# A change to a kernel

A Trainium2 kernel in Tile for eight cores. Each change is traced through the code before it is run; then its result is given, and at the end why.

## The inputs

From the reference program:

~~~python
D_MODEL = 1024
BATCH = 1
SEQ = 2048
DEPTH = 1
SSM_WIDTH = 512
SSM_GROUP = 16
SSM_GROUPS = SSM_WIDTH // SSM_GROUP
SSM_STATE = 64
ATT_HEADS = 8
ATT_HEAD_DIM = 64
ATT_WIDTH = ATT_HEADS * ATT_HEAD_DIM
KV_LATENT = 128
IDX_HEADS = 4
IDX_HEAD_DIM = 64
TOPK_MAX = 256
Q_BLOCK = 128
FFN_HIDDEN = ((-(-8 * D_MODEL // 3) + 255) // 256) * 256
IN_SIZES = (SSM_WIDTH, ATT_WIDTH, KV_LATENT, IDX_HEADS * IDX_HEAD_DIM, IDX_HEAD_DIM, IDX_HEADS, D_MODEL, D_MODEL)
D_IN = sum(IN_SIZES)
EPS = 1e-6
kernel_name = "hybrid_s5_dsa_swiglu_adaln"
~~~

The reference program's inputs, by name, type and shape, before any split over the cores:

~~~text
x: bfloat16 [1, 2048, 1024]
c: bfloat16 [1, 1024]
w_mod: bfloat16 [1, 1024, 6144]
b_mod: bfloat16 [1, 6144]
norm1_g: bfloat16 [1, 1024]
w_in: bfloat16 [1, 1024, 3524]
ssm_a_re: bfloat16 [1, 32, 64]
ssm_a_im: bfloat16 [1, 32, 64]
ssm_log_dt: bfloat16 [1, 32]
ssm_b_re: bfloat16 [1, 32, 64, 16]
ssm_b_im: bfloat16 [1, 32, 64, 16]
ssm_c_re: bfloat16 [1, 32, 16, 64]
ssm_c_im: bfloat16 [1, 32, 16, 64]
ssm_d: bfloat16 [1, 512]
w_ssm_glu: bfloat16 [1, 512, 2048]
b_ssm_glu: bfloat16 [1, 2048]
kv_norm_g: bfloat16 [1, 128]
idx_k_norm_g: bfloat16 [1, 64]
w_uk: bfloat16 [1, 128, 8, 64]
w_uv: bfloat16 [1, 128, 8, 64]
w_attn_proj: bfloat16 [1, 512, 1024]
w_out: bfloat16 [1, 1024, 1024]
norm2_g: bfloat16 [1, 1024]
w_ffn_gate: bfloat16 [1, 1024, 2816]
w_ffn_up: bfloat16 [1, 1024, 2816]
w_ffn_down: bfloat16 [1, 2816, 1024]
final_g: bfloat16 [1024]
~~~

## The kernel

This version passes the check below. Parts that the changes do not touch are left out, as marked.

~~~python
import math
import numpy as np
import concourse.bass as bass
from concourse import mybir
from concourse.replica_groups import PhysicalAddress, get_dma_mask_from_physical, logical_to_physical_core_id
F32 = mybir.dt.float32
BF16 = mybir.dt.bfloat16
F16 = mybir.dt.float16
ACT = mybir.ActivationFunctionType
OP = mybir.AluOpType
AX = mybir.AxisListType
CORES = ("core_a", "core_b", "hbm")
GROUPS = [list(range(8))]
# ... lines 14 to 17 left out
D, HID, TOPK = 1024, 2816, 256
C_XS, C_Q, C_IX, C_GA = 0, 512, 1024, 1476
N_IX = 452
SPAN = 2.0 ** 13
ACC = 2.0 ** -14
DELTA = SPAN * 2.0 ** -31
QS = 256.0
NEG_S = -3.0 * SPAN
# ... lines 26 to 37 left out
def kernel(tc, ins, outs):
    nc = tc.nc
    out = outs[0]
    vec, act, pool, pe, sp = nc.vector, nc.scalar, nc.gpsimd, nc.tensor, nc.sync
    import contextlib
    st = contextlib.ExitStack()
    with st:
        cst = st.enter_context(tc.sbuf_pool(name="cst", bufs=1))
# ... lines 46 to 53 left out
            return phase.enter_context(tc.sbuf_pool(name=name, bufs=1, reuse_waits="tile"))
        er = newpool("er")
        ps = st.enter_context(tc.psum_pool(name="ps", bufs=4))
        pl = st.enter_context(tc.psum_pool(name="pl", bufs=2))
        def T(shape, dt, name, p=cst, **kw):
            return p.tile(list(shape), dt, name=name, **kw)
        def mmps(name="mm"):
            return ps.tile([128, 512], F32, name=name, tag="mm")
        def allgather(dst, src, stream=None):
            with tc.collective(replica_groups=GROUPS, shared_outs=[dst], sems=1, stream=stream) as cc:
                (r,) = cc.sems
                n = len(src.shape) - 1
                f = " ".join("abcd"[:n])
                inc = cc.remote_dma_broadcast_einops(dst, src, remote_sem=r, repeat=f"R p {f} -> S p R {f}")
                cc.wait_inc(r, inc, acquire=[dst])
        def alltoall(dst, src, stream=None):
            with tc.collective(replica_groups=GROUPS, shared_outs=[dst], sems=1, stream=stream) as cc:
                (r,) = cc.sems
                inc = cc.remote_dma_broadcast_einops(
                    dst, src, remote_sem=r, rearrange="R (S c) f -> S (R c) f", sizes={"S": 8, "R": 8})
                cc.wait_inc(r, inc, acquire=[dst])
        ET = mybir.EngineType
        start = contextlib.ExitStack()
        start.enter_context(tc.manual_schedule(engines={ET.PE, ET.Activation, ET.DVE, ET.Pool, ET.SP}))
        crw = T([8, 128], BF16, "crw")
        sp.dma_start(crw[:], ins["c"][0].rearrange("(k p) -> k p", p=128))
        pid = sp.partition_id()
        lvals = nc.inline_tensor(np.repeat(np.arange(8, dtype=np.float32)[:, None], 128, 1).reshape(8, 128, 1))
        lval = T([128, 1], F32, "lval")
        sp.dma_start(lval[:], lvals[bass.ds(pid, 1)].rearrange("o p f -> (o p) f"))
        wmod = T([128, 8, 768], BF16, "wmod", er, tag="w0")
        wmv = ins["w_mod"][0].rearrange("(k p) n -> p k n", p=128)
        sp.dma_start(wmod[:, 0:4], wmv[:, 0:4])
        act.dma_start(wmod[:, 4:8], wmv[:, 4:8])
        x_sb = T([128, 2, D], BF16, "x_sb", big)
        xv = ins["x"][0].rearrange("(t j l) d -> l j t d", l=8, j=128)
        sp.dma_start(x_sb[:], xv[bass.ds(pid, 1)].rearrange("o j t d -> (o j) t d"))
        def wview(name, c0=None, c1=None):
            v = ins[name][0]
            if c0 is not None:
                v = v[:, c0:c1]
            return v.rearrange("(k p) n -> p k n", p=128)
        wix = T([128, 8, N_IX], BF16, "wix", er)
        idf = T([128, 128], F32, "idf")
        pool.memset(idf[:], 0.0)
        pool.affine_select(out=idf[:], in_=idf[:], compare_op=OP.not_equal, fill=1.0, base=0,
                           pattern=[[-1, 128]], channel_multiplier=1)
        mhalf = T([128, 8], F32, "mhalf")
        pool.memset(mhalf[:], -0.5)
        ddB = T([128, 8, 256], F32, "ddB", er)
        pool.iota(ddB[:], pattern=[[1, 8], [8, 256]], base=-1024, channel_multiplier=-8,
                  allow_small_or_imprecise_dtypes=True)
        rows = T([46, 128], BF16, "rows")
        pool.dma_start(rows[24:30, :], ins["b_mod"][0].rearrange("(k p) -> k p", p=128))
        pool.dma_start(rows[8:16, :], ins["norm1_g"][0].rearrange("(k p) -> k p", p=128))
        pool.dma_start(rows[16:24, :], ins["norm2_g"][0].rearrange("(k p) -> k p", p=128))
        pool.dma_start(rows[30:46, :], ins["b_ssm_glu"][0].rearrange("(k p) -> k p", p=128))
        pool.dma_start(rows[0:8, :], ins["final_g"].rearrange("(k p) -> k p", p=128))
        def bcast(ap_1d, n, name):
            t = T([128, n], BF16, name)
            pool.dma_start(t[:], ap_1d.unsqueeze(0).broadcast_to([128, n]))
# ... lines 115 to 120 stand in the diff
            v = ins[name][0].rearrange("(g s) " + pat + " -> s g " + pat, s=8)
            return v[bass.ds(pid, 1)].rearrange("o g " + pat + " -> (o g) " + pat)
        rws = T([12, 128], BF16, "rws")
        crow = T([64, 2, 2, 64], BF16, "crow")
        br = T([128, 4, 16], BF16, "br")
        bi = T([128, 4, 16], BF16, "bi")
        ldt = T([128, 4], BF16, "ldt")
        ldv = ins["ssm_log_dt"][0].rearrange("(g s) -> s g", s=8)[bass.ds(pid, 1)]
        sp.dma_start(ldt[:], ldv.broadcast_to([128, 4]))
        dre = mine("ssm_a_re", "p").unsqueeze(1).broadcast_to([4, 2, 64])
        dim_ = mine("ssm_a_im", "p").unsqueeze(1).broadcast_to([4, 2, 64])
        sp.dma_start(rws[0:4, :].rearrange("g (h p) -> g h p", h=2), dre)
        sp.dma_start(rws[4:8, :].rearrange("g (h p) -> g h p", h=2), dim_)
        dv = ins["ssm_d"][0].rearrange("(g s c) -> s g c", s=8, c=16)[bass.ds(pid, 1)].rearrange("o g c -> (o g) c")
        sp.dma_start(rws[8:12, :].rearrange("g (l c) -> g l c", l=8), dv.unsqueeze(1).broadcast_to([4, 8, 16]))
        for h in range(2):
            for bt, nm in ((br, "ssm_b_re"), (bi, "ssm_b_im")):
                sp.dma_start(bt[64 * h:64 * h + 64], mine(nm, "p c").rearrange("g p c -> p g c"))
        for i, nm in enumerate(("ssm_c_re", "ssm_c_im")):
            for g in range(4):
                sp.dma_start(crow[16 * g:16 * g + 16, i, 0, :], mine(nm, "c p")[g])
        idb = T([128, 128], BF16, "idb")
        vec.tensor_copy(idb[:], idf[:])
        ones_f = T([128, 128], F32, "ones_f")
        vec.memset(ones_f[:], 1.0)
        idh = T([128, 128], F16, "idh")
        vec.tensor_copy(idh[:], idf[:])
        ones_h = T([128, 128], F16, "ones_h")
        vec.memset(ones_h[:], 1.0)
        def rsqrt_pool(dst, src, w):
            pool.tensor_tensor(out=dst, in0=src, in1=mhalf[:, 0:w], op=OP.pow)
        tp = ps.tile([128, 512], BF16, name="tp", tag="mm")
        pe.transpose(tp[:, 0:8], crw[:, :], idb[0:8, 0:8])
        condf = T([128, 8], F32, "condf")
        act.activation(condf[:], tp[:, 0:8], ACT.Silu)
        cond2 = T([128, 8, 2], BF16, "cond2")
        vec.tensor_copy(cond2[:, :, 0], condf[:])
        vec.tensor_tensor(out=cond2[:, :, 1], in0=condf[:], in1=cond2[:, :, 0], op=OP.subtract)
        accA = T([128, 8, 128], F32, "accA", big)
        accB = T([128, 8, 256], F32, "accB", big, tag="accB")
        lvA = T([128, 1], F32, "lvA")
        vec.tensor_scalar(lvA[:], lval[:], -1024.0, None, op0=OP.add)
        ddd = T([128, 8, 128], F32, "ddd", er)
        dd2 = T([128, 8, 256], F32, "dd2", er)
        act.activation(dd2[:], ddB[:], ACT.Copy, scale=-DELTA * ACC)
        for acc, n, lv in ((accA, 128, lvA), (accB, 256, lval)):
            vec.tensor_scalar(acc[:], ddB[:, :, 0:n], lv[:, 0:1], NEG_S * ACC, op0=OP.is_gt, op1=OP.mult)
            if n == 128:
                vec.tensor_scalar(ddd[:], ddB[:, :, 0:n], 1024.0, -DELTA * ACC, op0=OP.add, op1=OP.mult)
                vec.tensor_tensor(out=acc[:], in0=acc[:], in1=ddd[:], op=OP.add)
        pms = []
        for kh in range(2):
            pm = pl.tile([128, 1024], F32, name="pm", tag="pb")
            for i in range(6):
                for k in range(4 * kh, 4 * kh + 4):
                    pe.matmul(pm[:, 2 * i:2 * i + 2], lhsT=wmod[:, k, 128 * i:128 * i + 128], rhs=cond2[:, k, :],
                              start=(k % 4 == 0), stop=(k % 4 == 3))
            pms.append(pm[:, 0:12].rearrange("p (i t) -> p i t", t=2))
        tp2 = ps.tile([128, 512], BF16, name="tp2", tag="mm")
        pe.transpose(tp2[:, 0:46], rows[:, :], idb[0:46, 0:46])
        mod6 = T([128, 6], F32, "mod6")
        m6 = T([128, 2, 6, 2], F32, "m6")
        vec.tensor_copy(m6[:, 0], pms[0])
        pvec = T([128, 46], F32, "pvec")
        vec.tensor_copy(pvec[:], tp2[:, 0:46])
        fg = pvec[:, 0:8]
        vec.tensor_tensor(out=m6[:, 1], in0=m6[:, 0], in1=pms[1], op=OP.add)
        vec.tensor_tensor(out=mod6[:], in0=m6[:, 1, :, 0], in1=pvec[:, 24:30], op=OP.add)
        vec.tensor_tensor(out=mod6[:], in0=mod6[:], in1=m6[:, 1, :, 1], op=OP.add)
        mod = T([128, 8, 6], F32, "mod")
        allgather(mod[:], mod6[:])
        actc = T([128, 3], F32, "actc")
        vec.memset(actc[:, 2:3], -MAGIC)
        vec.memset(actc[:, 0:1], 0.25)
        vec.memset(actc[:, 1:2], MAGIC)
        cuts = (2.0 * TOPK - 1024 - 1.5, TOPK - 0.5)
        edges = (-7.5 * DELTA, 2048.5 * DELTA)
        nedge = T([128, 2], F32, "nedge")
        cut4, edge4 = T([128, 4], F32, "cut4"), T([128, 4], F32, "edge4")
        for e in range(2):
            vec.memset(edge4[:, 2 * e:2 * e + 2], edges[e])
            for t in range(2):
# ... lines 203 to 227 stand in the diff
        xn = T([128, 2, D], F32, "xn", er)
        for t in range(2):
            act.activation(sq[t][:], x_sb[:, t, :], ACT.Square, accum_out=ssv[:, t:t + 1])
            vec.tensor_scalar(ssv[:, t:t + 1], ssv[:, t:t + 1], 1.0 / D, EPS, op0=OP.mult, op1=OP.add)
            rsqrt_pool(rs1[:, t:t + 1], ssv[:, t:t + 1], 1)
# ... lines 233 to 242 stand in the diff
        shift1, scale1, gate1 = modf[:, 0:8], modf[:, 8:16], modf[:, 16:24]
# ... lines 244 to 249 stand in the diff
        ul = T([128, 8, 256], BF16, "ul", er)
        pts_ = [pl.tile([128, 1024], F32, name="pix", tag="pb") for _ in range(2)]
        trs = {}
        def xtrans(t):
            for k in range(8):
                if t == 0 and k % 2 == 0:
                    tx = mmps("tx")
                    trs[k], trs[k + 1] = tx[:, 0:256], tx[:, 256:512]
                pe.transpose(trs[k][:, 128 * t:128 * t + 128], xn[:, t, 128 * k:128 * k + 128], idf[:])
        def proj(k):
            for t in range(2):
                for i, u in enumerate((uh, ul)):
                    pe.matmul(pts_[t][:, 0:N_IX], lhsT=u[:, k, 128 * t:128 * t + 128], rhs=wix[:, k, :],
                              start=(k == 0 and i == 0), stop=(k == 7 and i == 1))
        svec = T([128, 12], F32, "svec")
        svt = pts_[1][:, 512:524]
        xtrans(0)
        pe.matmul(svt, lhsT=rws[:, :], rhs=idb[0:12, 0:12], start=True, stop=True)
        xtrans(1)
        act.copy(svec[:], svt)
        trg = pt_("trg", (128, 4, 4, NP))
        are, aim = svec[:, 0:4], svec[:, 4:8]
        ar = pt_("ar", p=er)
        ptt(ar[:], are, dtv[:], OP.mult)
        tau = pt_("tau", p=er)
        ptt(tau[:], aim, dtv[:], OP.mult)
        pts(tau[:], tau[:], 1.0 / TWO_PI, None, OP.mult)
        rnd = pt_("rnd", p=er)
        pts(rnd[:], tau[:], MAGIC, MAGIC, OP.add, OP.subtract)
        ptt(tau[:], tau[:], rnd[:], OP.subtract)
        t8 = pt_("t8")
        pts(t8[:], tau[:], 8.0, None, OP.mult)
        pts(rnd[:], t8[:], MAGIC, MAGIC, OP.add, OP.subtract)
        ptt(t8[:], t8[:], rnd[:], OP.subtract)
        ang = pt_("ang", (128, 4, 4, NP), p=er)
        mg = pt_("mg", (128, 2, 4, NP))
        def outer(o, v, w):
            ptt(o, v.unsqueeze(1).broadcast_to([128, 4, NP]), w.unsqueeze(2).broadcast_to([128, 4, NP]), OP.mult)
        outer(ang[:, 0], nir[:], tau[:])
        outer(ang[:, 2], ni9[:], tau[:])
        for kd in (0, 2):
            pts(ang[:, kd], ang[:, kd], phi[:, kd // 2:kd // 2 + 1], None, OP.add)
        outer(mg[:, 0], nir[:], ar[:])
        outer(mg[:, 1], ni9[:], ar[:])
        for kd in (0, 2):
            pool.tensor_copy(ang[:, kd + 1], ang[:, kd])
            pts(ang[:, kd], ang[:, kd], 0.25, None, OP.add)
        angf = ang[:].rearrange("p a g n -> p (a g n)")
        rnd2 = pt_("rnd2", (128, 16 * NP), p=er)
        pts(rnd2[:], angf, MAGIC, MAGIC, OP.add, OP.subtract)
        ptt(angf, angf, rnd2[:], OP.subtract)
        lb = pt_("lb", (128, 2, 4))
        lba = pt_("lba", (128, 2, 4), p=er)
        pts(lba[:, 1], tau[:], 0.0, None, OP.add)
        pts(lba[:, 0], tau[:], 0.25, None, OP.add)
        lbr = pt_("lbr", (128, 2, 4), p=er)
        pts(lbr[:], lba[:], MAGIC, MAGIC, OP.add, OP.subtract)
        ptt(lba[:], lba[:], lbr[:], OP.subtract)
        pool.tensor_copy(crow[:, :, 1, :], crow[:, :, 0, :])
        for k in range(8):
            ut = T([128, 256], F32, "ut", wk, tag="w", bufs=11)
            act.activation(ut[:], trs[k], ACT.Identity, scale=a1[:, k:k + 1], bias=shift1[:, k:k + 1])
            vec.tensor_copy(uh[:, k, :], ut[:])
            vec.tensor_tensor(out=ul[:, k, :], in0=ut[:], in1=uh[:, k, :], op=OP.subtract)
            proj(k)
            if k == 3:
                wxs = wtile("wxs", [128, 8, 512], wview("w_in", C_XS, C_XS + 512), uh[:, 3, 0:1])
                wq = wtile("wq", [128, 8, 512], wview("w_in", C_Q, C_Q + 512), uh[:, 3, 0:1])
                wuk = T([128, 512], BF16, "wuk", big)
                sp.dma_start(wuk[:], ins["w_uk"][0].rearrange("c h d -> c (h d)"))
                wuv = T([128, 512], BF16, "wuv", big)
                sp.dma_start(wuv[:], ins["w_uv"][0].rearrange("c h d -> c (h d)"))
        act.activation(mg[:], mg[:], ACT.Exp)
        act.activation(trg[:].rearrange("p a g n -> p (a g n)"), angf, ACT.Sin, scale=TWO_PI)
        act.activation(lb[:], lba[:], ACT.Sin, scale=TWO_PI)
        vec.tensor_tensor(out=accB[:], in0=accB[:], in1=dd2[:], op=OP.add)
        xst = T([128, 4, 256], BF16, "xst", big, tag="xst")
        pxs = []
        def xs_proj(gp, g2):
            if g2 == 0:
                pxs.append(mmps("px"))
            g = 2 * gp + g2
            for k in range(8):
                pe.matmul(pxs[gp][:, 256 * g2:256 * g2 + 256], lhsT=wxs[:, k, 128 * g:128 * g + 128], rhs=uh[:, k, :], start=(k == 0), stop=(k == 7))
        def xs_copy(gp):
            act.copy(xst[:, 2 * gp:2 * gp + 2, :].rearrange("p a b -> p (a b)"), pxs[gp][:])
        xs_proj(0, 0)
        xs_proj(0, 1)
        kts = T([128, 256], F16, "kts", er)
        kvs = T([128, 512], F16, "kvs", er)
        stk, stc = T([128, 2], F32, "stk"), T([128, 2], F32, "stc")
        rk_, rc_ = T([128, 2], F32, "rk_"), T([128, 2], F32, "rc_")
        jq = T([128, 192], BF16, "jq")
        s8 = T([128, 2, 4], F32, "s8")
        r8 = T([128, 2, 4], F32, "r8")
        for t in range(2):
# ... lines 346 to 365 stand in the diff
        for t in range(2):
            act.activation(jq[:, 0:128], pts_[t][:, 0:128], ACT.Square, scale=128.0 ** -0.5, accum_out=stc[:, t:t + 1])
        KT = T([128, 8, 256], F16, "KT", big, tag="KT")
        allgather(KT[:], kts[:])
        inv_norm(1)
        vec.tensor_scalar(stc[:], stc[:], EPS, None, op0=OP.add)
        rsqrt_pool(rc_[:], stc[:], 2)
        xs_proj(1, 0)
        qhl = T([128, 2, 4, 256], F16, "qhl", big, tag="qhl")
        qhT, qlT = qhl[:, 0], qhl[:, 1]
        qls = []
        def q_ops(t):
            qn = T([128, 4, 64], F32, "qn", sml)
            qh = T([128, 4, 2, 64], F16, "qh", sml)
            qnb = qn[:].unsqueeze(2).broadcast_to([128, 4, 2, 64])
            qlo = T([128, 4, 2, 64], F16, "qlo", sml)
            qls.append(qlo)
            def tr(src, dst):
                th = ps.tile([128, 512], F16, name="thq", tag="mm")
                for h in range(4):
                    pe.transpose(th[:, 128 * h:128 * h + 128], src[:, h].rearrange("p a b -> p (a b)"), idh[:])
                return lambda: act.copy(dst[:, :, 128 * t:128 * t + 128], th[:].rearrange("p (h q) -> p h q", h=4))
# ... lines 388 to 394 stand in the diff
        wa = T([128, 2, 4], F32, "wa", sml)
        wsum = T([128, 2], F32, "wsum", sml)
        wn = T([128, 2, 4], F32, "wn", sml)
        lo = T([128, 2], F32, "lo", sml)
        qa[0]()
        qa[1]()
        qa[3]()()
        qa[2]()
        vec.tensor_tensor(out=wa[:], in0=s8[:], in1=r8[:], op=OP.mult)
        qb[0]()
        for t in range(2):
# ... lines 406 to 413 stand in the diff
        act.copy(kvs[:, 0:256], cth[:, 0:256])
        kv = T([128, 8, 512], F16, "kv", big)
# ... lines 416 to 422 stand in the diff
        vec.tensor_scalar(wsum[:], wsum[:], 1e-30, None, op0=OP.add)
        vec.reciprocal(wsum[:], wsum[:])
# ... lines 425 to 436 stand in the diff
        pw2 = T([128, NIT + 1], F32, "pw2")
        sp.dma_start(pw2[:], ptab[:, :])
        idx9 = T([128, 9], F32, "idx9")
        pool.iota(idx9[:], pattern=[[2, 9]], base=0, channel_multiplier=0, allow_small_or_imprecise_dtypes=True)
# ... lines 441 to 464 stand in the diff
                pi = mmps("pi") if step % 2 == 0 else pl.tile([128, 1024], F32, name="pi", tag="pb")[:, 0:512]
                kr = KT[:, r0:r0 + rs_, 0:n]
                pv = pi if step % 2 else pi[:]
                pe.matmul(pv, lhsT=qhT[:, h, 128 * t:128 * t + 128], rhs=kr, start=True, stop=False)
                pe.matmul(pv, lhsT=qlT[:, h, 128 * t:128 * t + 128], rhs=kr, start=False, stop=True)
# ... lines 470 to 476 stand in the diff
            tcp = ps.tile([128, 512], BF16, name="tcp", tag="mm")
            pe.transpose(tcp[:, 0:64], crow[:, i].rearrange("p a b -> p (a b)"), idb[0:64, 0:64])
            act.copy(crt[:, i].rearrange("p g c -> p (g c)"), tcp[:, 0:64])
            act.mul(crn[:, i].rearrange("p g c -> p (g c)"), tcp[:, 0:64], -1.0)
        score(0, 0, 2)
        qb_copies = [qb[3](), qb[4]()]
        score(0, 2, 4)
        qb_copies[0]()
# ... lines 485 to 490 stand in the diff
        score(1, 6, 7)
# ... lines 492 to 501 stand in the diff
        def tiny(name, w=1):
            return T([128, w], F32, name, sml, tag=name, bufs=2)
        def countA(neg_thr, c, jk=jkA):
            act.activation(jk[:], accs[0], ACT.Sign, scale=1.0 / ACC, bias=neg_thr, accum_out=c)
        cs2 = T([128, 2, 2], F32, "cs2", sml)
        for e in range(2):
            countA(nedge[:, e:e + 1], cs2[:, e, 0:1])
        act.activation(lng[:, 0], lng[:, 1], ACT.Identity, bias=actc[:, 0:1])
        lnrs = {}
        for hf in (0, 1):
# ... lines 512 to 528 stand in the diff
        cim = pt_("cim", p=md)
        ptt(cre[:], lm1[:], are, OP.mult)
        ptt(tq[:], lb[:, 1], aim, OP.mult)
        ptt(cre[:], cre[:], tq[:], OP.add)
        ptt(cre[:], cre[:], den[:], OP.mult)
        ptt(cim[:], lb[:, 1], are, OP.mult)
        ptt(tq[:], lm1[:], aim, OP.mult)
        ptt(cim[:], cim[:], tq[:], OP.subtract)
        ptt(cim[:], cim[:], den[:], OP.mult)
        def bc16(a):
            return a.unsqueeze(2).broadcast_to([128, 4, 16])
        bbr = pt_("bbr", (128, 4, 16), p=md)
        bbi = pt_("bbi", (128, 4, 16), p=md)
        tb = pt_("tb", (128, 4, 16), p=md)
        ptt(bbr[:], br[:], bc16(cre[:]), OP.mult)
        ptt(tb[:], bi[:], bc16(cim[:]), OP.mult)
        ptt(bbr[:], bbr[:], tb[:], OP.subtract)
        ptt(bbi[:], bi[:], bc16(cre[:]), OP.mult)
        ptt(tb[:], br[:], bc16(cim[:]), OP.mult)
        ptt(bbi[:], bbi[:], tb[:], OP.add)
        WET = T([128, 4, 8, 16], BF16, "WET", md)
        WSWT = T([128, 4, 8, 16], BF16, "WSWT", md)
        WY = T([128, 4, 9, 16], BF16, "WY", md)
        WY2 = T([128, 4, 9, 16], BF16, "WY2", md)
        def pair(dst, n, terms, op):
            os_ = []
            for q, (kd, coef) in enumerate(terms):
                o = T([128, 4, 9, 16], F32, f"pr{q}", md, tag=f"pr{q}")
                ptt(o[:, :, 0:n, :], coef.unsqueeze(2).broadcast_to([128, 4, n, 16]),
                    trg[:, kd, :, 0:n].unsqueeze(3).broadcast_to([128, 4, n, 16]), OP.mult)
                os_.append(o[:, :, 0:n, :])
            ptt(dst[:], os_[0], os_[1], op)
        pair(WET, 8, ((0, bbr[:]), (1, bbi[:])), OP.subtract)
        X = T([128, 4, 256], BF16, "X", big, tag="X")
        alltoall(X[:].rearrange("p g j -> p (g j)"), xst[:].rearrange("p g j -> p (g j)"))
        pair(WSWT, 8, ((1, bbr[:]), (0, bbi[:])), OP.add)
        for hf in (0, 1):
            ptt(lng[:, hf], lng[:, hf], lnrs[hf][:], OP.subtract)
        pair(WY, 9, ((2, crt[:, 0]), (3, crt[:, 1])), OP.subtract)
        def f_cst():
            act.activation(cst_t[:], lng[:], ACT.Sin, scale=TWO_PI)
        CTt, STt = cst_t[:, 0], cst_t[:, 1]
        wide = T([128, 2048], F32, "wide", md)
        w16 = wide[:].bitcast(F16)
        y16, j16 = w16[:, 0:2048], w16[:, 2048:4096]
        def countB(thr, c):
            vec.tensor_scalar(j16, y16, thr, None, op0=OP.is_ge, op1=OP.add, accum_out=c)
        wukT = T([128, 4, 128], BF16, "wukT", md)
        qT = T([128, 4, 256], F16, "qT", md, tag="zc")
        qlat = T([128, 8, 256], F16, "qlat", big)
        qlv = qlat[:].rearrange("p (a b) j -> p a b j", b=2)
        def f_wuk():
            tw = ps.tile([128, 512], BF16, name="tw", tag="mm")
            for hp in range(4):
                pe.transpose(tw[:, 128 * hp:128 * hp + 128], wuk[:, 128 * hp:128 * hp + 128], idb[:])
            act.copy(wukT[:].rearrange("p a b -> p (a b)"), tw[:])
        def f_q(gp):
            pq = mmps("pq")
            for g2 in range(2):
                hp = 2 * gp + g2
                for k in range(8):
                    pe.matmul(pq[:, 256 * g2:256 * g2 + 256], lhsT=wq[:, k, 128 * hp:128 * hp + 128], rhs=uh[:, k, :],
# ... lines 591 to 602 left out
        def f_gmm(i):
            pgs[i] = pg = pl.tile([128, 1024], F32, name="pg", tag="pb")
            for f in range(4):
                for k in range(8):
                    pe.matmul(pg[:, 256 * f:256 * f + 256], lhsT=wg[i][:, k, 128 * f:128 * f + 128], rhs=uh[:, k, :],
# ... lines 608 to 613 left out
        def f_row():
            tpm = ps.tile([128, 512], BF16, name="tpm", tag="mm")
            pe.transpose(tpm[0:24, 0:128], m24[:], idb[:])
# ... lines 617 to 619 left out
            sp.dma_start(gbc[:], scr.unsqueeze(0).broadcast_to([128, 3, D]))
        wes = {}
        def f_we(src, nm):
            dst = T([128, 4, 128], BF16, nm, md, tag="wsw" if nm == "WSW" else nm)
# ... lines 624 to 629 left out
        WT = T([128, 4, 128], BF16, "WT", md)
        def f_toep():
            fpad = T([128, 4, 240], BF16, "fpad", md)
            ypad = T([128, 4, 256], BF16, "ypad", md)
# ... lines 634 to 637 left out
            ss["dgd"] = dgd = T([128, 4, 128], BF16, "dgd", md, tag="dgd")
            for g in range(4):
                pts(dgd[:, g, :], idf[:], svec[:, 8 + g:9 + g], None, OP.mult)
# ... lines 641 to 651 left out
        def f_ep(gp):
            if gp == 0:
                ss["Ep"] = T([128, 4, 256], F32, "Ep", md, tag="Ep")
                ss["Zs"] = T([128, 4, 256], F32, "Zs", md, tag="lnr")
                pool.memset(ss["Zs"][:, :, 0:1], 0.0)
            pe1, pe2 = mmps("pe1"), mmps("pe2")
            for g2 in range(2):
                g = 2 * gp + g2
                pe.matmul(pe1[:, 256 * g2:256 * g2 + 256], lhsT=wes["WE"][:, g, :], rhs=X[:, g, :], start=True, stop=True)
                pe.matmul(pe2[:, 256 * g2:256 * g2 + 256], lhsT=wes["WSW"][:, g, :], rhs=X[:, g, :], start=True, stop=True)
            sl = slice(2 * gp, 2 * gp + 2)
            t1 = T([128, 512], F32, "t1", md, tag="rl", bufs=RLB)
# ... lines 664 to 666 left out
            ptt(ev, ev, t1[:], OP.add)
        def f_zs(gp):
            Ep, Zs = ss["Ep"], ss["Zs"]
            for g in (2 * gp, 2 * gp + 1):
                vec.tensor_tensor_scan(out=Zs[:, g, 1:256], data0=m8[:, g:g + 1].broadcast_to([128, 255]), data1=Ep[:, g, 0:255],
                                       initial=0.0, op0=OP.mult, op1=OP.add)
            if gp == 0:
                ss["zc"] = T([128, 4, 256], BF16, "zc", md, tag="zc")
                ss["zsn"] = T([128, 4, 256], BF16, "zsn", md, tag="zsn")
# ... lines 676 to 678 left out
            ptt(ss["zc"][:, sl, 1:256], Zs[:, sl, 1:256], CTt[:, sl, 0:255], OP.mult)
            ptt(ss["zsn"][:, sl, 1:256], Zs[:, sl, 1:256], STt[:, sl, 0:255], OP.mult)
        gy = T([128, 4, 256], BF16, "gy", big, tag="xst")
        def f_y(gp):
            py = mmps("py")
            for g2 in range(2):
                g = 2 * gp + g2
                o = py[:, 256 * g2:256 * g2 + 256]
                pe.matmul(o, lhsT=WT[:, g, :], rhs=X[:, g, :], start=True, stop=False)
# ... lines 688 to 697 left out
        vec.tensor_scalar(y16, accs[1], 1.0 / ACC, None, op0=OP.mult)
# ... lines 699 to 703 left out
        vec.tensor_tensor(out=lt_[:], in0=csf, in1=cut4[:], op=OP.is_lt)
        vec.tensor_tensor(out=ge[:], in0=csf, in1=cut4[:], op=OP.is_ge)
        for m6_, on, big_ in ((m6lo, lt_, NEG), (m6hi, ge, -NEG)):
            vec.scalar_tensor_tensor(out=m6_[:, 0:2].rearrange("p e t -> p (e t)"), in0=on[:], scalar=big_, in1=edge4[:], op0=OP.mult, op1=OP.add)
        vec.tensor_reduce(out=lo2[:], in_=m6lo[:].rearrange("p e t -> p t e"), axis=AX.X, op=OP.max)
        vec.tensor_reduce(out=hi2[:], in_=m6hi[:].rearrange("p e t -> p t e"), axis=AX.X, op=OP.min)
        vec.tensor_tensor(out=wd2[:], in0=hi2[:], in1=lo2[:], op=OP.subtract)
# ... lines 711 to 713 left out
        vec.scalar_tensor_tensor(out=tt1[:], in0=wd2[:, 1:2], scalar=0.5, in1=lo2[:, 1:2], op0=OP.mult, op1=OP.add)
        vec.scalar_tensor_tensor(out=ttA[:], in0=wd2[:, 0:1], scalar=-0.5, in1=lo2[:, 0:1], op0=OP.mult, op1=OP.subtract)
# ... lines 716 to 729 left out
        def stepA_move():
            if itA[0] < NITA:
                nt = tiny("ntA")
                vec.scalar_tensor_tensor(out=nt[:], in0=state[0][2][:], scalar=state[0][1][:, itA[0]:itA[0] + 1], in1=state[0][0][:],
                                         op0=OP.subtract, op1=OP.add)
                state[0][0] = nt
        for i in range(NIT):
# ... lines 737 to 749 left out
            vec.scalar_tensor_tensor(out=tn[:], in0=dl[:], scalar=wt[:, ix:ix + 1], in1=tt, op0=OP.subtract, op1=OP.add)
# ... lines 751 to 753 left out
            if ib == NST - 1:
                th_ = tiny("thB")
                vec.tensor_scalar(th_[:], tn[:], wt[:, ib:ib + 1], None, op0=OP.add)
                if loB is None:
# ... lines 758 to 763 left out
                if loB is None:
                    vec.tensor_tensor(out=l2[:], in0=tn[:], in1=fz[:], op=OP.subtract)
                else:
                    vec.scalar_tensor_tensor(out=l2[:], in0=tn[:], scalar=fz[:, 0:1], in1=loB, op0=OP.subtract, op1=OP.add)
                w2 = tiny("w2B")
                vec.scalar_tensor_tensor(out=w2[:], in0=fz[:], scalar=2.0, in1=wt[:, ib:ib + 1], op0=OP.mult, op1=OP.add)
                if i + 1 < NIT:
# ... lines 771 to 773 left out
                    vec.tensor_scalar(y16, accs[1], 1.0 / ACC, loB, op0=OP.mult, op1=OP.subtract)
# ... lines 775 to 777 left out
            for fn in fill.get(i, ()):
                fn()
# ... lines 780 to 783 left out
        def finish(t):
            tot = 1024 * (t + 1)
            if t == 0:
                loA = tiny("loA")
                vec.scalar_tensor_tensor(out=loA[:], in0=state[0][0][:], scalar=-1.0, in1=state[0][2][:], op0=OP.mult, op1=OP.subtract)
                state[0] = [loA, state[0][1][:, NITA - 1:NITA]]
            lo, wd_ = state[t]
            nhi = tiny(f"nhi{t}")
            vec.tensor_scalar(nhi[:], lo[:], -1.0, wd_[:, 0:1], op0=OP.mult, op1=OP.subtract)
            hi = tiny(f"hi{t}")
            vec.tensor_scalar(hi[:], lo[:], wd_[:, 0:1], ACC, op0=OP.add, op1=OP.mult)
            low = tiny(f"low{t}")
            vec.scalar_tensor_tensor(out=low[:], in0=wd_[:, 0:1], scalar=-0.5, in1=lo[:], op0=OP.mult, op1=OP.add)
            c = tiny(f"ch{t}", t + 1)
            def count(i):
                jk = jkA if t == 1 else T([128, 1024], BF16, "jkC", at, tag="hn", bufs=2)
                act.activation(jk[:], accs[t][:, 1024 * i:1024 * i + 1024], ACT.Sign, scale=1.0 / ACC, bias=nhi[:, 0:1], accum_out=c[:, i:i + 1])
            counts[t] = count
            if t == 1:
                y = wide
                vec.scalar_tensor_tensor(out=y[:], in0=accs[t], scalar=hi[:, 0:1], in1=accs[t], op0=OP.is_ge, op1=OP.subtract, reverse1=True)
            else:
                y = T([128, 1024], F32, "yA", big, tag="KT")
# ... lines 807 to 813 left out
            if t == 1:
                pool.tensor_tensor(out=rk[:], in0=rk[:], in1=c[:, 1:2], op=OP.subtract)
            pool.tensor_scalar(rk[:], rk[:], 16.0, None, op0=OP.min)
            oh = tiny(f"oh{t}", 9)
            pool.tensor_scalar(oh[:], idx9[:], rk[:, 0:1], None, op0=OP.subtract)
# ... lines 819 to 830 left out
            vec.scalar_tensor_tensor(out=thr[:], in0=low[:], scalar=ACC, in1=thr[:], op0=OP.mult, op1=OP.max)
# ... lines 832 to 843 left out
        wglu = [wtile(f"wglu{i}", [128, 2, 2048], wview("w_ssm_glu")[:, 2 * i:2 * i + 2, :]) for i in range(2)]
        wap = wtile("wap", [128, 4, 1024], wview("w_attn_proj"))
        wo = [wtile(f"wo{i}", [128, 4, 1024], wview("w_out")[:, 4 * i:4 * i + 4, :]) for i in range(2)]
        GY = T([128, 4, 256], BF16, "GY", big, tag="X")
# ... lines 848 to 850 left out
        pool.tensor_scalar(hb[:], pvec[:, 38:46], 0.5, None, op0=OP.mult)
        next(finB)
        def glu(f):
# ... lines 854 to 860 left out
            act.activation(sg[:], pv[:, 256:512], ACT.Tanh, scale=0.5, bias=hb[:, f:f + 1])
            sv = T([128, 256], F32, "sv", wk, tag="w", bufs=11)
            act.activation(sv[:], pv[:, 0:256], ACT.Identity, bias=pvec[:, 30 + f:31 + f])
# ... lines 864 to 870 left out
        def logits_half(n, hf):
# ... lines 872 to 875 left out
            for q2 in range(2):
                r0 = (hf * 2 + q2) * rsl
                pe.matmul(pb[:, 512 * q2:512 * q2 + 512], lhsT=qlat[:, h, 128 * t:128 * t + 128],
                          rhs=cT[:, r0:r0 + rsl, 0:w], start=True, stop=True)
# ... lines 880 to 895 left out
        at = newpool("at")
        attT = T([128, 4, 256], BF16, "attT", big)
        pairs, oTs = {}, {}
        def a_mask(n):
# ... lines 900 to 903 left out
            for hf, pb in enumerate(hs[n]["pb"]):
                m1 = T([128, 1], F32, "m1", sml, tag="m1", bufs=6)
                vec.tensor_tensor_reduce(out=ng[:, o + 1024 * hf:o + 1024 * hf + 1024], in0=pb[:], in1=mbs[t][:, 1024 * hf:1024 * hf + 1024],
                                         scale=-1.0, scalar=m0, op0=OP.add, op1=OP.min, accum_out=m1[:])
                m0 = m1[:, 0:1]
            hs[n].update(ng=ng, m=m0)
        def a_exp(n):
# ... lines 911 to 916 left out
            act.activation(P[:, o:o + tot], hs[n]["ng"][:, o:o + tot], ACT.Exp, scale=-1.0, bias=hs[n]["m"],
# ... lines 918 to 928 left out
        def a_evict(n, dve=False):
            t, h = heads[n]
            for k8, tr in enumerate(hs[n]["tr"]):
# ... lines 932 to 975 left out
        u2s = [T([128, 4, 256], BF16, "u2a", big, tag="KT"), T([128, 4, 256], BF16, "u2b", big, tag="qhl")]
# ... lines 977 to 1010 left out
        def m_sq(t, q, c0, c1):
            sqh = T([128, 768], BF16, "sqh", at, tag="sqh")
            act.activation(sqh[:, 0:c1 - c0], h[:, t, c0:c1], ACT.Square, scale=D ** -0.5, accum_out=ms["v", t][:, q:q + 1])
        def m_norm(t):
# ... lines 1015 to 1019 left out
            if t == 1:
                act.activation(hn[:], h[:, t, :], ACT.Copy, scale=r[:, 0:1])
# ... lines 1022 to 1031 left out
        def m_u2e(t):
            for k in range(8):
                o, i_ = u2(k, 128 * t, 128 * t + 128), ms["tu"][k // 4][:, 128 * (k % 4):128 * (k % 4) + 128]
                if (k >= 4) != (t == 1):
                    act.activation(o, i_, ACT.Identity, scale=a2[:, k:k + 1], bias=shift2[:, k:k + 1])
                else:
                    vec.tensor_scalar(o, i_, a2[:, k:k + 1], shift2[:, k:k + 1], op0=OP.mult, op1=OP.add)
# ... lines 1039 to 1044 left out
        for s in range(16):
# ... lines 1046 to 1063 left out
            if p is not None:
# ... lines 1065 to 1179 left out
        def tail(t, ob):
            hf = T([128, D], F32, "hf", lt, tag="hf", bufs=2)
# ... lines 1182 to 1184 left out
            for i, (c0, c1) in enumerate(cols[t]):
# ... lines 1186 to 1189 left out
                if i >= n - 2:
                    a = 0 if i == n - 2 else c0
                    act.activation(sqt[:, 0:c1 - a], h[:, t, a:c1], ACT.Square, scale=D ** -0.5, accum_out=v[:, i - n + 2:i - n + 3])
                (vec if i == n - 1 else pool).tensor_tensor(out=hf[:, cs], in0=h[:, t, cs], in1=gbc[:, 2, cs], op=OP.mult)
# ... lines 1194 to 1196 left out
            for i, o in enumerate(ob):
                src = hf[:, osz[t] * i:osz[t] * i + osz[t]]
                if i % 2:
                    act.activation(o[:], src, ACT.Copy, scale=r[:, 0:1])
# ... lines 1201 to 1228 left out
~~~

## The check

Each version is built for the chip and then run in the instruction-level simulator with its race detector on. The run must end, and the outputs must be finite and agree with the reference within bounds. A version can fail by a data race, a semaphore race, a deadlock, NaN or inf, wrong values, a read of memory that it has not written, or a refusal by the build. The simulator fills memory that was never written with NaN and refuses most reads of bytes that still belong to an earlier tile. Tile gives a tile its slot at its first write; tiles of one tag take their slots in the order in which the code first writes them, while other ready work may be reordered; a deadlock over slots is found when the kernel is built.

## Change 1, to the kernel above

~~~diff
--- before.py
+++ after.py
@@ -115,6 +115,25 @@
             return t
         gc = bcast(ins["kv_norm_g"][0], 128, "gc")
         gk = bcast(ins["idx_k_norm_g"][0], 64, "gk")
+        def pt_(name, shape=(128, 4), p=cst):
+            return T(list(shape), F32, name, p)
+        def ptt(o, a, b, op):
+            pool.tensor_tensor(out=o, in0=a, in1=b, op=op)
+        def pts(o, a, s1, s2, o1, o2=None):
+            if o2 is None:
+                pool.tensor_scalar(o, a, s1, None, op0=o1)
+            else:
+                pool.tensor_scalar(o, a, s1, s2, op0=o1, op1=o2)
+        ni9 = pt_("ni9", (128, 9), p=er)
+        pool.iota(ni9[:], pattern=[[1, 9]], base=0, channel_multiplier=0, allow_small_or_imprecise_dtypes=True)
+        phi = pt_("phi", (128, 2), p=er)
+        pool.memset(phi[:], 0.0)
+        pool.memset(phi[64:128, 0:1], -0.25)
+        pool.memset(phi[64:128, 1:2], 0.25)
+        NP = 9
+        nir = pt_("nir", (128, NP), p=er)
+        pool.iota(nir[:], pattern=[[-1, NP]], base=7, channel_multiplier=0, allow_small_or_imprecise_dtypes=True)
+        pool.memset(nir[:, 8:9], 0.0)
         pool.memset(wix[:, 0, 0:1], 0.0)
         sp.dma_start(wix[:], wview("w_in", C_IX, C_IX + N_IX))
         def mine(name, pat):
@@ -203,25 +222,6 @@
                 vec.memset(cut4[:, 2 * e + t:2 * e + t + 1], cuts[t])
         for e in range(2):
             vec.memset(nedge[:, e:e + 1], -edges[e])
-        def pt_(name, shape=(128, 4), p=cst):
-            return T(list(shape), F32, name, p)
-        def ptt(o, a, b, op):
-            pool.tensor_tensor(out=o, in0=a, in1=b, op=op)
-        def pts(o, a, s1, s2, o1, o2=None):
-            if o2 is None:
-                pool.tensor_scalar(o, a, s1, None, op0=o1)
-            else:
-                pool.tensor_scalar(o, a, s1, s2, op0=o1, op1=o2)
-        ni9 = pt_("ni9", (128, 9), p=er)
-        pool.iota(ni9[:], pattern=[[1, 9]], base=0, channel_multiplier=0, allow_small_or_imprecise_dtypes=True)
-        phi = pt_("phi", (128, 2), p=er)
-        pool.memset(phi[:], 0.0)
-        pool.memset(phi[64:128, 0:1], -0.25)
-        pool.memset(phi[64:128, 1:2], 0.25)
-        NP = 9
-        nir = pt_("nir", (128, NP), p=er)
-        pool.iota(nir[:], pattern=[[-1, NP]], base=7, channel_multiplier=0, allow_small_or_imprecise_dtypes=True)
-        pool.memset(nir[:, 8:9], 0.0)
         ssv = T([128, 2], F32, "ssv")
         sq = [T([128, D], BF16, f"sq{t}", er) for t in range(2)]
         rs1 = T([128, 2], F32, "rs1")
@@ -233,10 +233,10 @@
             vec.tensor_scalar(xn[:, t, :], x_sb[:, t, :], rs1[:, t:t + 1], None, op0=OP.mult)
         dtv = T([128, 4], F32, "dtv")
         act.activation(dtv[:], ldt[:], ACT.Exp)
-        def wtile(name, shape, view, after=None):
+        def wtile(name, shape, view, after=None, eng=vec):
             t = T(shape, BF16, name, ring, tag="w", bufs=RING)
             if after is not None:
-                vec.tensor_copy(t[:, 0, 0:1], after)
+                eng.tensor_copy(t[:, 0, 0:1], after)
             sp.dma_start(t[:], view)
             return t
         modf = mod[:].rearrange("p r i -> p (r i)")
@@ -244,6 +244,11 @@
         shift2, scale2, gate2 = modf[:, 24:32], modf[:, 32:40], modf[:, 40:48]
         a1 = T([128, 8], F32, "a1")
         vec.scalar_tensor_tensor(out=a1[:], in0=scale1, scalar=1.0, in1=pvec[:, 8:16], op0=OP.add, op1=OP.mult)
+        m24 = T([128, 24], BF16, "m24")
+        for i, g_ in enumerate((gate1, gate2, fg)):
+            vec.tensor_copy(m24[:, 8 * i:8 * i + 8], g_)
+        a2 = T([128, 8], F32, "a2")
+        vec.scalar_tensor_tensor(out=a2[:], in0=scale2, scalar=1.0, in1=pvec[:, 16:24], op0=OP.add, op1=OP.mult)
         gkm = T([128, 1], F32, "gkm")
         vec.tensor_reduce(out=gkm[:], in_=gk[:], axis=AX.X, op=OP.max, apply_absolute_value=True)
         uh = T([128, 8, 256], BF16, "uh", big)
@@ -346,20 +351,23 @@
             act.activation(jq[:, 128:192], pts_[t][:, 384:448], ACT.Square, scale=0.125, accum_out=stk[:, t:t + 1])
         vec.tensor_scalar(stk[:], stk[:], EPS, None, op0=OP.add)
         rsqrt_pool(rk_[:], stk[:], 2)
-        for t in range(2):
+        def q_squares(t):
             for h in range(4):
                 act.activation(jq[:, 0:64], pts_[t][:, 128 + 64 * h:192 + 64 * h], ACT.Square, accum_out=s8[:, t, h:h + 1])
+        q_squares(0)
         def inv_norm(t):
             vec.tensor_scalar(s8[:, t], s8[:, t], 1e-30, None, op0=OP.add)
             rsqrt_pool(r8[:, t], s8[:, t], 4)
         kth = ps.tile([128, 1024], F16, name="kth", tag="mm")
         kn = T([128, 2, 64], F32, "kn", sml)
         kc = T([128, 2, 128], F16, "kc", sml)
+        cnf = T([128, 2, 128], F32, "cnf", er)
         for t in range(2):
             vec.scalar_tensor_tensor(out=kn[:, t], in0=pts_[t][:, 384:448], scalar=rk_[:, t:t + 1], in1=gk[:], op0=OP.mult, op1=OP.mult)
+        q_squares(1)
         vec.tensor_copy(kc[:, :, 0:64], kn[:])
+        vec.tensor_tensor(out=kc[:, :, 64:128], in0=kn[:], in1=kc[:, :, 0:64], op=OP.subtract)
         inv_norm(0)
-        vec.tensor_tensor(out=kc[:, :, 64:128], in0=kn[:], in1=kc[:, :, 0:64], op=OP.subtract)
         for t in range(2):
             pe.transpose(kth[:, 128 * t:128 * t + 128], kc[:, t], idh[:])
         act.copy(kts[:], kth[:, 0:256])
@@ -388,7 +396,7 @@
             return [lambda: vec.scalar_tensor_tensor(out=qn[:], in0=pts_[t][:, 128:384].rearrange("p (h d) -> p h d", d=64), scalar=QS,
                                                      in1=r8[:, t, :].unsqueeze(2).broadcast_to([128, 4, 64]), op0=OP.mult, op1=OP.mult),
                     lambda: vec.tensor_copy(qh[:], qnb),
-                    lambda: vec.tensor_tensor(out=qlo[:], in0=qnb, in1=qh[:], op=OP.subtract),
+                    lambda: (vec, pool)[t].tensor_tensor(out=qlo[:], in0=qnb, in1=qh[:], op=OP.subtract),
                     lambda: tr(qh, qhT), lambda: tr(qlo, qlT)]
         qa, qb = q_ops(0), q_ops(1)
         wrow = T([128, 2, 4], F32, "wrow")
@@ -406,8 +414,10 @@
             vec.tensor_tensor(out=wa[:, t, :], in0=wa[:, t, :], in1=pts_[t][:, 448:452], op=OP.mult)
         qa[4]()()
         xs_proj(1, 1)
+        xs_copy(0)
         for t in range(2):
-            vec.scalar_tensor_tensor(out=kvs[:, 256 + 128 * t:384 + 128 * t], in0=pts_[t][:, 0:128], scalar=rc_[:, t:t + 1], in1=gc[:], op0=OP.mult, op1=OP.mult)
+            act.activation(cnf[:, t], pts_[t][:, 0:128], ACT.Copy, scale=rc_[:, t:t + 1])
+        pool.tensor_tensor(out=kvs[:, 256:512].rearrange("p (t c) -> p t c", t=2), in0=cnf[:], in1=gc[:].unsqueeze(1).broadcast_to([128, 2, 128]), op=OP.mult)
         cth = ps.tile([128, 1024], F16, name="cth", tag="mm")
         for t in range(2):
             pe.transpose(cth[:, 128 * t:128 * t + 128], kvs[:, 256 + 128 * t:384 + 128 * t], idh[:])
@@ -416,7 +426,6 @@
         allgather(kv[:], kvs[:])
         cT = kv[:, :, 0:256]
         cN = kv[:, :, 256:512].rearrange("p r (t c) -> p r t c", t=2)
-        xs_copy(0)
         vec.tensor_reduce(out=wsum[:], in_=wa[:], axis=AX.X, op=OP.add, apply_absolute_value=True)
         qb[1]()
         vec.tensor_scalar(wsum[:], wsum[:], gkm[:, 0:1], 8.5, op0=OP.mult, op1=OP.mult)
@@ -425,12 +434,7 @@
         for t in range(2):
             vec.tensor_scalar(wrow[:, t, :], wa[:, t, :], wsum[:, t:t + 1], SPAN * ACC / QS, op0=OP.mult, op1=OP.mult)
         qb[2]()
-        m24 = T([128, 24], BF16, "m24")
-        for i, g_ in enumerate((gate1, gate2, fg)):
-            vec.tensor_copy(m24[:, 8 * i:8 * i + 8], g_)
-        a2 = T([128, 8], F32, "a2")
-        vec.scalar_tensor_tensor(out=a2[:], in0=scale2, scalar=1.0, in1=pvec[:, 16:24], op0=OP.add, op1=OP.mult)
-        wg = [wtile(f"wg{i}", [128, 8, 512], wview("w_in", C_GA + 512 * i, C_GA + 512 * (i + 1)), KT[:, 0, 0:1]) for i in range(4)]
+        wg = [wtile(f"wg{i}", [128, 8, 512], wview("w_in", C_GA + 512 * i, C_GA + 512 * (i + 1)), KT[:, 0, 0:1], pool) for i in range(4)]
         wgv, wuv_ = wview("w_ffn_gate"), wview("w_ffn_up")
         wdv = ins["w_ffn_down"][0].rearrange("(k p) n -> p k n", p=128)
         ptab = nc.inline_tensor(np.repeat((2.0 ** -np.arange(NIT + 1, dtype=np.float32))[None], 128, 0))
@@ -441,24 +445,24 @@
         mone = T([128, 4], F32, "mone")
         pool.memset(mone[:], -1.0)
         m6lo, m6hi = T([128, 3, 2], F32, "m6lo"), T([128, 3, 2], F32, "m6hi")
-        low_edge = [
-            lambda: vec.tensor_scalar(wn[:], wrow[:], 0.0, None, op0=OP.min),
-            lambda: vec.tensor_reduce(out=lo[:], in_=wn[:], axis=AX.X, op=OP.add),
-            lambda: vec.tensor_scalar(lo[:], lo[:], gkm[:, 0:1], 8.02 * QS / ACC, op0=OP.mult, op1=OP.mult),
-            lambda: vec.tensor_scalar(m6lo[:, 2], lo[:], -(2.0 ** -10) * SPAN, None, op0=OP.add),
-            lambda: vec.tensor_scalar(m6hi[:, 2], lo[:], (1.0 - 2.0 ** -10) * SPAN, None, op0=OP.add)]
         md = newpool("md")
         lng = T([128, 2, 4, 256], F32, "lng", md)
         nio = pt_("nio", (128, 256), p=md)
         pool.iota(nio[:], pattern=[[1, 256]], base=0, channel_multiplier=0, allow_small_or_imprecise_dtypes=True)
         for g in range(4):
             pts(lng[:, 1, g, :], nio[:], t8[:, g:g + 1], None, OP.mult)
+        pts(wn[:], wrow[:], 0.0, None, OP.min)
+        ptt(wn[:, :, 0:2], wn[:, :, 0:2], wn[:, :, 2:4], OP.add)
+        ptt(lo[:], wn[:, :, 0], wn[:, :, 1], OP.add)
+        pts(lo[:], lo[:], gkm[:, 0:1], 8.02 * QS / ACC, OP.mult, OP.mult)
+        pts(m6lo[:, 2], lo[:], -(2.0 ** -10) * SPAN, None, OP.add)
+        pts(m6hi[:, 2], lo[:], (1.0 - 2.0 ** -10) * SPAN, None, OP.add)
         tiles = ((accA, 128, 1024), (accB, 256, 2048))
         def score(t, s0=0, s1=99):
             step = -1
             acc, n, tot = tiles[t]
             rs_ = 512 // n
-            for h, r0 in [(h, r0) for q in range(0, 8, 2 * rs_) for h in range(4) for r0 in (q, q + rs_)]:
+            for h, r0 in [(h, r0) for q in range(8 - 2 * rs_, -1, -2 * rs_) for h in range(4) for r0 in (q, q + rs_)]:
                 step += 1
                 if not s0 <= step < s1:
                     continue
@@ -470,7 +474,11 @@
                 rl = T([128, 512], F32, "rl", md, tag="rl", bufs=RLB)
                 act.activation(rl[:], pv, ACT.Relu)
                 av = acc[:, r0:r0 + rs_, :].rearrange("p r j -> p (r j)")
-                vec.scalar_tensor_tensor(out=av, in0=rl[:], scalar=wrow[:, t, h:h + 1], in1=av, op0=OP.mult, op1=OP.add)
+                if t == 1 and r0 == 6:
+                    act.activation(rl[:], rl[:], ACT.Copy, scale=wrow[:, t, h:h + 1])
+                    pool.tensor_tensor(out=av, in0=av, in1=rl[:], op=OP.add)
+                else:
+                    vec.scalar_tensor_tensor(out=av, in0=rl[:], scalar=wrow[:, t, h:h + 1], in1=av, op0=OP.mult, op1=OP.add)
         crt = pt_("crt", (128, 2, 4, 16), p=md)
         crn = pt_("crn", (128, 2, 4, 16), p=md)
         def ctab(i):
@@ -485,6 +493,17 @@
         score(0, 4, 6)
         qb_copies[1]()
         score(0, 6)
+        for hf in range(2):
+            ptt(trg[:, 2 * hf:2 * hf + 2], trg[:, 2 * hf:2 * hf + 2], mg[:, hf].unsqueeze(1).broadcast_to([128, 2, 4, NP]), OP.mult)
+        ptt(lb[:], lb[:], mg[:, 1, :, 1].unsqueeze(1).broadcast_to([128, 2, 4]), OP.mult)
+        m8 = pt_("m8", p=md)
+        pool.tensor_copy(m8[:], mg[:, 1, :, 8])
+        den = pt_("den", p=md)
+        tq = pt_("tq", p=md)
+        ptt(den[:], are, are, OP.mult)
+        ptt(tq[:], aim, aim, OP.mult)
+        ptt(den[:], den[:], tq[:], OP.add)
+        pool.tensor_tensor(out=den[:], in0=den[:], in1=mone[:], op=OP.pow)
         score(1, 0, 2)
         xs_copy(1)
         score(1, 2, 6)
@@ -492,10 +511,7 @@
         ctab(0)
         score(1, 7, 10)
         ctab(1)
-        for i, fn in enumerate(low_edge):
-            score(1, 10 + i, 11 + i)
-            fn()
-        score(1, 15, 16)
+        score(1, 10)
         accs = [a[:].rearrange("p r j -> p (r j)") for a in (accA, accB)]
         cst_t = lng
         jkA = T([128, 1024], BF16, "jkA", md, tag="rl", bufs=RLB)
@@ -512,17 +528,6 @@
             lnrs[hf] = T([128, 4, 256], F32, f"lnr{hf}", md, tag=("lnr", "Ep")[hf])
             act.activation(lnrs[hf][:], lng[:, hf], ACT.Identity, bias=actc[:, 1:2])
             act.activation(lnrs[hf][:], lnrs[hf][:], ACT.Identity, bias=actc[:, 2:3])
-        for hf in range(2):
-            ptt(trg[:, 2 * hf:2 * hf + 2], trg[:, 2 * hf:2 * hf + 2], mg[:, hf].unsqueeze(1).broadcast_to([128, 2, 4, NP]), OP.mult)
-        ptt(lb[:], lb[:], mg[:, 1, :, 1].unsqueeze(1).broadcast_to([128, 2, 4]), OP.mult)
-        m8 = pt_("m8", p=md)
-        pool.tensor_copy(m8[:], mg[:, 1, :, 8])
-        den = pt_("den", p=md)
-        tq = pt_("tq", p=md)
-        ptt(den[:], are, are, OP.mult)
-        ptt(tq[:], aim, aim, OP.mult)
-        ptt(den[:], den[:], tq[:], OP.add)
-        pool.tensor_tensor(out=den[:], in0=den[:], in1=mone[:], op=OP.pow)
         lm1 = pt_("lm1", p=md)
         pts(lm1[:], lb[:, 0], -1.0, None, OP.add)
         cre = pt_("cre", p=md)
~~~

### Trace

1. The hunks, in order.
 - pt_/ptt/pts, ni9, phi, NP, nir move ahead of `pool.memset(wix[:, 0, 0:1], 0.0)` (pool er, Pool engine).
 - `wtile` gains `eng=vec`.
 - m24 and a2 move up beside a1.
 - The q squares become `q_squares(t)`, with t=1 after the kn loop; cnf [128,2,128] F32 is added in er; kc's low half moves before `inv_norm(0)`.
 - qlo for t=1 goes to Pool.
 - `xs_copy(0)` moves up; the kvs product becomes ACT into cnf, then Pool.
 - The wg tag copies go to Pool.
 - low_edge moves from DVE to Pool; the score order of r0 is reversed; r0 == 6 of t=1 uses ACT and Pool.
 - The trg/lb/m8/den block moves ahead of `score(1, 0, 2)`; `score(1, 10)` replaces the interleaved calls.

2. Early Pool block. Is a name used before it exists? `T`, `er` and `cst` are defined above it. `NP = 9` precedes `nir`, and the later users `trg`, `ang`, `outer` come afterwards. phi is zeroed in full, then rows 64:128 are overwritten per column, partition by partition on the same cores, and Tile orders these overlapping writes anyway. Closed.

3. m24 and a2. Their inputs are gate1, gate2 and scale2, slices of `modf` over the gathered `mod`, and `fg`/`pvec`, written by `vec.tensor_copy(pvec[:], tp2[:, 0:46])`. The shift2/scale2/gate2 line stands directly above a1. The preceding a1 already makes DVE wait for the gather, so no new kind of wait arises. f_row reads m24 much later. Names and bytes are in place.

4. q_squares. ACT writes s8[:, 0] before the definition of `inv_norm`, and s8[:, 1] after the two kn instructions. `inv_norm(0)` reads s8[:, 0] and `inv_norm(1)` comes after `allgather(KT[:], kts[:])`, so both halves are written first. Could DVE reading pts_[1][:, 384:448] and ACT reading pts_[1][:, 128:384] collide in one bank? The Trainium skill's PSUM page says reads on one bank and quadrant collide too. Tile's bank tracking orders such a pair within a tensor, and the trace order, kn then squares, gives a plain chain with no cycle. kc[:, :, 64:128] needs kn and kc[:, :, 0:64], both written just above. Closed.

5. qlo on Pool. `lambda: (vec, pool)[t].tensor_tensor(...)` binds t as the parameter of `q_ops`, so qb is t=1 whatever outer loops do. Its operands qn, qh and qlo are SBUF tiles in sml, so no PSUM reaches Pool. `qb[2]()` precedes `qb[4]()`, and the transposes wait for Pool. Ahead of it on Pool stand rsqrt for r8 and rc_ and the kvs product, none of which needs qlo. No loop.

6. xs_copy(0) and cnf. The "mm" tag has 4 slots. In order after the tx tiles come px0, kth, px1, th of `qa[3]`, th of `qa[4]`, cth. th of `qa[4]` is the fifth and takes a slot freed by kth's copy, as kth was read by `act.copy(kts...)` long before. cth then needs one more, and th of `qa[3]` was copied at `qa[3]()()`. px0 is now freed earlier by ACT, whose source finished in xs_proj(0, 1). No added wait closes a ring.

7. Does anyone read cnf unwritten? The two ACT copies with `scale=rc_[:, t:t + 1]` fill cnf[:, 0] and cnf[:, 1]; rc_ comes from rsqrt_pool earlier in Pool order. Pool then multiplies cnf [128,2,128] by gc broadcast to [128,2,128] into kvs[:, 256:512] viewed [128,2,128]. All are SBUF operands. PE transposes of kvs[:, 256 + 128t : 384 + 128t] and `allgather(kv[:], kvs[:])` follow. The chain is ACT, Pool, PE, ACT (`act.copy(kvs[:, 0:256]...)`), acyclic. cnf adds 1024 bytes per partition to er; the total cannot be formed since other sizes are left out.

8. wg on Pool. `eng.tensor_copy(t[:, 0, 0:1], after)` reads KT[:, 0, 0:1], an SBUF F16 column, into BF16. Can Pool stall for ever here? The KT gather depends on kts, hence on rk_ and kn, whose Pool work is earlier. The kv gather's Pool product is also earlier. For the ring slots, RING is left out; wq is used only in f_q, after the scores. Any slot awaiting wq would already have stopped DVE, which the scores need, at this same position before the change. wxs is released by xs_proj(1, 1), on PE ahead of this. SP's DMA into each tile follows the copy. Closed for the printed lines.

9. Low edge on Pool. wn = min(wrow, 0) for [128,2,4]; columns 0:2 += columns 2:4; lo = column 0 + column 1: the sum of four heads, equal to the old reduce up to rounding. lo is scaled by gkm and 8.02·QS/ACC, and m6lo[:, 2] and m6hi[:, 2] get the old constants. The `wn` and `lo` tiles exist above. wrow is complete before this in DVE order. The final reduces over m6lo and m6hi come after, and Tile orders DVE behind Pool. No unwritten edge remains.

10. Score order. t=0: n=128, rs_=4, so `range(0, -1, -8)` is [0], with r0 in (0, 4): 8 steps, unchanged. t=1: n=256, rs_=2, so `range(4, -1, -4)` is [4, 0]. Step 0 is (h0, r0=4), step 1 (h0, 6), step 7 (h3, 6), step 8 (h0, 0), step 15 (h3, 2). Calls 0–2, 2–6, 6–7, 7–10 and 10–99 cover 0..15 once. All 8 ranks and 4 heads are covered, and even or odd steps still alternate PSUM pools.

11. The r0 == 6 branch, steps 1, 3, 5, 7. ACT scales rl in place by wrow[:, 1, h], then Pool adds it to accB columns 6:8. All are SBUF operands. Heads are added in the same order, and DVE handles the other ranks, disjoint bytes. accB's dd2 addition on DVE was earlier. Can the "rl" slots ring up? ACT at step s waits for a slot released by an earlier step, whose Pool add or DVE `scalar_tensor_tensor` comes earlier. Pool's items ahead of it need wrow (DVE, before the scores), t8, and the trg, lb and mg values from ACT's Exp and Sin, issued well before. `lng` in md may wait for er tiles; their printed readers are all earlier than it on each queue. No cycle.

12. The moved trg block. trg (Sin), mg (Exp) and lb (Sin) are finished by ACT before xs_proj(0, 0). mone is memset before the `pow`. m8, den and tq are md tiles with names of their own, created after `md`. The ctab calls read only crow. lm1 and cre still follow with lb scaled, and `pair` reads trg after scaling. `ptt` writes each product once: the old block is deleted.

13. Weighing. Every new operand is in SBUF or read by ACT, every moved value has its writer ahead of it, and the in-order queues form no loop on the printed lines. The riskiest new access is Pool's accumulation into accB under manual order with the shared "rl" slots; the disjoint columns and the earlier Pool prerequisites close it. Left-out RING, RLB and other sizes keep a small doubt. The forecast is a pass.

Verdict before the run: it passes the check (chance of passing: 85 in 100).

### Result

The version passed the check.

## Why change 1 passed

A near version deadlocked:

~~~text
concourse.bass_interp.DeadlockException: Deadlock detected!
Tile pi_650 (needed by I-651, InstMatmult from kernel.py::471) is waiting for a slot of tag 'mm' of pool 'ps' (bufs=4); all of that tag's slots are held by px_458, px_520, thq_640, thq_645.
If the tiles on a line above must be live at the same time, raise bufs= for their tag or give some of them another tag.
Core 0, ins I-652, InstMatmult from kernel.py::472 deadlocked waiting for instruction I-651, InstMatmult from kernel.py::471 to start in instruction I-652
Core 0, ins I-654, InstActivation from kernel.py::474 deadlocked waiting for instruction I-652, InstMatmult from kernel.py::472 to complete in instruction I-654
[cut]
~~~

From that version to this one:

~~~diff
--- before.py
+++ after.py
@@ -415,4 +415,5 @@
         qa[4]()()
         xs_proj(1, 1)
+        xs_copy(0)
         for t in range(2):
             act.activation(cnf[:, t], pts_[t][:, 0:128], ACT.Copy, scale=rc_[:, t:t + 1])
@@ -492,5 +493,4 @@
         score(0, 4, 6)
         qb_copies[1]()
-        xs_copy(0)
         score(0, 6)
         for hf in range(2):
~~~

The deciding place is tag "mm" of pool ps, `bufs=4`, at `score(0, 2, 4)`. Its step 2 is even and takes `mmps("pi")`. By then `qb_copies = [qb[3](), qb[4]()]` has written two thq tiles, whose copies come later: `qb_copies[0]()` after this call, `qb_copies[1]()` after `score(0, 4, 6)`. px1 also waits for `xs_copy(1)`, after `score(1, 0, 2)`. That is three slots held. Here `xs_copy(0)` stands right after `xs_proj(1, 1)`, so px0 is free and pi takes the fourth slot.

In the near version `xs_copy(0)` came only after `qb_copies[1]()`. All four slots were then held by px_458, px_520, thq_640 and thq_645, as the message lists. pi_650 waited (I-651), so the second matmul I-652 and then the Relu I-654 waited. The ACT copies that free any of the four are issued after that Relu under `tc.manual_schedule`, so the ring closed.

The rule comes from the code and the message: a slot's releasing read must not be queued behind work that needs the slot. No skill page decides it. Before the change `xs_copy(0)` also stood ahead of the scores, after `allgather(kv[:], kvs[:])`; that protected the earlier passing kernel.

The trace in hindsight. The forecast was right. Step 6 came nearest, with px0 "now freed earlier by ACT", but it stopped at cth and never counted px1, both thq and pi at `score(0, 2, 4)`; step 13 ranked the accB addition riskiest instead.

Step 2 is false in "on the same cores": `phi[64:128, 0:1]` counts its cores from partition 64, so partition 64 falls to core 0 there and core 4 in `phi[:]`.

Step 12 is false in "are finished by ACT before xs_proj(0, 0)": they are only issued earlier in the code, and those PE matmuls wait for none of them. It is also false in "The ctab calls read only crow": their `pe.transpose` reads `idb` too, which does not touch the moved block.

The pass settles the doubt of steps 7, 8 and 11 about RING, RLB and the other sizes left out, for the build and the simulator only; a chip was not run.

To carry over. When a change moves an evacuation copy among uses of one PSUM tag, count the tag's live tiles at each later allocation, and where they hold all its `bufs` slots, check that at least one holder's releasing read is issued on its engine before the work that needs the new slot.
